# A change to a kernel

A Trainium2 kernel in Tile. Each change is traced through the code before it is run; then its result is given, and at the end why.

## The inputs

From the reference program:

~~~python
D_MODEL = 1024
BATCH = 1
SEQ = 256
DEPTH = 2
CTX_LEN = 256
GRID_W = 64
EPS = 1e-6
A_HEADS = 4
A_QK = 128
A_V = 256
A_WIDTH = A_HEADS * A_V
A_CHUNK = 64
F_BIAS_LO = 3.0
F_BIAS_HI = 6.0
B_HEADS = 8
B_QK = 64
B_V = 128
B_WIDTH = B_HEADS * B_V
B_QBLOCK = 128
ROPE_AXIS_DIM = B_QK // 2
ROPE_THETA = 10000.0
C_GROUPS = 4
C_GROUP_DIM = 256
C_WIDTH = C_GROUPS * C_GROUP_DIM
N_BRANCH = 3
COL_SIZES = (
    A_HEADS * A_QK, A_HEADS * A_QK, A_WIDTH, 4 * A_HEADS, A_WIDTH, A_WIDTH,
    B_HEADS * 2 * B_QK, B_HEADS * 2 * B_QK, B_WIDTH, B_WIDTH,
    C_WIDTH, C_WIDTH,
    N_BRANCH * D_MODEL,
)
D_IN = 2 * A_HEADS * A_QK + 3 * A_WIDTH + 4 * A_HEADS + 4 * B_HEADS * B_QK + 2 * B_WIDTH + 2 * C_WIDTH + N_BRANCH * D_MODEL
kernel_name = "hybrid_mlstm_diffattn_fourier_prefix_block"
_drawn_inputs = setup_inputs
def setup_inputs(seed: int = 0) -> dict:
    key = jax.random.key(seed)
    ks = jax.random.split(key, 24)
    f32 = jnp.float32
    nrm = lambda k, shape, s: jax.random.normal(k, shape, f32) * s
    f_base = jnp.linspace(F_BIAS_LO, F_BIAS_HI, A_HEADS, dtype=f32)
    zeros_h = jnp.zeros((A_HEADS,), f32)
    b_if = jnp.concatenate([zeros_h, f_base, zeros_h, f_base])[None, :] + nrm(ks[8], (DEPTH, 4 * A_HEADS), 0.1)
    return {
        "x": nrm(ks[0], (BATCH, SEQ, D_MODEL), 1.0),
        "c": nrm(ks[1], (BATCH, D_MODEL), 1.0),
        "ctx": nrm(ks[2], (BATCH, CTX_LEN, D_MODEL), 1.0),
        "c_ctx": nrm(ks[3], (D_MODEL,), 1.0),
        "norm_w": 1.0 + nrm(ks[4], (DEPTH, D_MODEL), 0.02),
        "w_ada": nrm(ks[5], (DEPTH, D_MODEL, 3 * D_MODEL), 0.5 * D_MODEL ** -0.5),
        "b_ada": nrm(ks[6], (DEPTH, 3 * D_MODEL), 0.02),
        "w_in": nrm(ks[7], (DEPTH, D_MODEL, D_IN), D_MODEL ** -0.5),
        "b_if": b_if,
        "a_norm_w": 1.0 + nrm(ks[9], (DEPTH, A_WIDTH), 0.02),
        "q_norm_w": 1.0 + nrm(ks[10], (DEPTH, B_QK), 0.02),
        "k_norm_w": 1.0 + nrm(ks[11], (DEPTH, B_QK), 0.02),
        "lambda_q1": nrm(ks[12], (DEPTH, B_QK), 0.1),
        "lambda_k1": nrm(ks[13], (DEPTH, B_QK), 0.1),
        "lambda_q2": nrm(ks[14], (DEPTH, B_QK), 0.1),
        "lambda_k2": nrm(ks[15], (DEPTH, B_QK), 0.1),
        "subln_w": 1.0 + nrm(ks[16], (DEPTH, B_V), 0.02),
        "w_a_out": nrm(ks[17], (DEPTH, A_WIDTH, D_MODEL), A_WIDTH ** -0.5),
        "w_b_out": nrm(ks[18], (DEPTH, B_WIDTH, D_MODEL), B_WIDTH ** -0.5),
        "w_c_out": nrm(ks[19], (DEPTH, C_WIDTH, D_MODEL), C_WIDTH ** -0.5),
        "w_out": nrm(ks[20], (DEPTH, D_MODEL, D_MODEL), D_MODEL ** -0.5),
    }
def setup_inputs(seed=0):
    import zlib
    import numpy as np
    out = dict(_drawn_inputs(seed))
    spreads = {}
    factors = {'norm_w': 8.0,
     'b_ada': 2.995,
     'a_norm_w': 8.0,
     'q_norm_w': 8.0,
     'k_norm_w': 8.0,
     'lambda_q1': 8.0,
     'lambda_k1': 6.671,
     'lambda_q2': 6.597,
     'lambda_k2': 8.0,
     'subln_w': 8.0}
    for name, (base, spread) in spreads.items():
        noise = np.random.default_rng([zlib.crc32(name.encode()), seed]).standard_normal(out[name].shape)
        drawn = base * np.exp(spread * noise) if base else spread * noise
        out[name] = jnp.asarray(drawn.astype(out[name].dtype))
    for name, factor in factors.items():
        out[name] = (out[name] * factor).astype(out[name].dtype)
    return out
~~~

## The kernel

This version passes the check below. Parts that the changes do not touch are left out, as marked.

~~~python
import math
from contextlib import ExitStack
import numpy as np
import concourse.bass as bass
import concourse.tile as tile
from concourse import mybir
from concourse._compat import with_exitstack
F32 = mybir.dt.float32
F32R = mybir.dt.float32r
ACTF = mybir.ActivationFunctionType
ALU = mybir.AluOpType
AX = mybir.AxisListType
# ... lines 13 to 16 left out
DEPTH = 2
KT = 8
O_AQ, O_AK, O_AV, O_AG, O_AO, O_AZ = 0, 512, 1024, 2048, 2064, 3088
O_BQ, O_BK, O_BV, O_BZ = 4112, 5136, 6160, 7184
O_CU, O_CZ, O_MG = 8208, 9232, 10256
NGEN = 28
# ... lines 23 to 28 stand in the diff
    if stream == 0:
        return [(o[0], 0, 256, 0), (o[1], 128 * o[1], 128, 256)]
    return [(o[0], 256, 256, 0), (o[1], 256, 256, 256), (o[2], 256, 256, 512), (o[3], 128 * o[3], 128, 768)]
def shape_constants():
# ... lines 33 to 38 left out
    rows = 256 // 64
    row = np.repeat(np.arange(rows, dtype=np.float32), 64)
    col = np.tile(np.arange(64, dtype=np.float32), rows)
    inv = (np.float32(10000.0) ** (-np.arange(0, 32, 2, dtype=np.float32) / np.float32(32))).astype(np.float32)
    ar = (row[:, None] * inv).astype(np.float32)
    ac = (col[:, None] * inv).astype(np.float32)
    cr, sr, cc, sc = np.cos(ar), np.sin(ar), np.cos(ac), np.sin(ac)
# ... lines 46 to 59 left out
def hybrid_kernel(ctx: ExitStack, tc: tile.TileContext, t):
    nc = tc.nc
    x_in, ctx_in, out = t["x"], t["ctx"], t["out"]
    const = ctx.enter_context(tc.tile_pool(name="const", bufs=1))
    wp = ctx.enter_context(tc.tile_pool(name="wp", bufs=1))
    gp = ctx.enter_context(tc.tile_pool(name="gp", bufs=1))
    sp = ctx.enter_context(tc.tile_pool(name="sp", bufs=1))
    pp = ctx.enter_context(tc.tile_pool(name="pp", bufs=1, space=PSUM))
# ... lines 68 to 73 stand in the diff
    def ctile(shape, dt, tag):
        return const.tile(shape, dt, tag=tag, name=nm(tag))
    def gen(shape, dt, name):
        return gp.tile(shape, dt, tag="g", name=nm(name), bufs=NGEN)
    def small(shape, tag, bufs=2, dt=F32):
        return sp.tile(shape, dt, tag=tag, name=nm(tag), bufs=bufs)
    def ps_main():
        return pp.tile([128, 512], F32, tag="pm", name=nm("pm"), bufs=MAINB)
    def ps_side():
        return pp.tile([128, 512], F32, tag="ps", name=nm("ps"), bufs=SIDEB)
    def ps_two():
        return pp.tile([128, 2, 512], F32, tag="p2", name=nm("p2"), bufs=TWOB)
    def f32(ap):
        return ap.bitcast(F32)
    def mm(o, a, b, start, stop):
        nc.tensor.matmul(out=o, lhsT=a, rhs=b, start=start, stop=stop)
    def split(src, hi, lo, scale=None):
        if scale is None:
            nc.scalar.copy(hi, src)
            nc.vector.tensor_tensor(lo, src, f32(hi), op=ALU.subtract)
        else:
            nc.scalar.activation(out=hi, in_=src, func=ACTF.Copy, scale=scale)
            nc.vector.scalar_tensor_tensor(lo, src, scale, f32(hi), op0=ALU.mult, op1=ALU.subtract)
# ... lines 97 to 101 left out
    selb = misc[:, 514:770].rearrange("p (j b) -> p j b", j=2)
# ... lines 103 to 108 left out
    xt = {}
    def load_x(i):
        xt[i] = gen([128, 1024], F32, "xt")
        src = ctx_in if i < 2 else x_in
        r0 = 128 * (i % 2)
# ... lines 114 to 158 left out
        nc.gpsimd.tensor_tensor(ss, ss, chalf.to_broadcast(shape), op=ALU.pow)
    def layer_params(l):
        p = {}
        lamt = gen([128, 4, 64], F32, "lamt")
        for i, n in enumerate(("lambda_q1", "lambda_k1", "lambda_q2", "lambda_k2")):
            nc.gpsimd.dma_start(out=lamt[:, i, :], in_=t[n][l:l + 1, :].to_broadcast([128, 64]))
        pr = gen([128, 2, 64], F32, "lampr")
        nc.vector.tensor_tensor(pr, lamt[:, 0:4:2, :], lamt[:, 1:4:2, :], op=ALU.mult)
        ls = small([128, 2], "lams", 1)
        nc.vector.tensor_reduce(ls, pr, axis=AX.X, op=ALU.add)
        nc.scalar.activation(out=ls, in_=ls, func=ACTF.Exp)
        nlam = small([128, 1], "nlam", 2)
        nc.vector.scalar_tensor_tensor(nlam, ls[:, 1:2], lam_init[l], ls[:, 0:1], op0=ALU.subtract, op1=ALU.subtract)
        p["nlam"] = nlam
        for i, n in enumerate(("q_norm_w", "k_norm_w")):
            wb = small([128, 64], f"wb{i}", 1)
            nc.gpsimd.dma_start(out=wb, in_=t[n][l:l + 1, :].to_broadcast([128, 64]))
            cw = small([128, 2, 64], f"cw{i}", 1)
            nc.vector.tensor_tensor(cw, ropet[:, :, 0:64], wb.unsqueeze(1).to_broadcast([128, 2, 64]), op=ALU.mult)
            sw = small([128, 2, 64], f"sw{i}", 1)
            wv = wb.rearrange("p (a h f) -> p a h f", a=2, h=2)
            rv = ropet[:, :, 64:128].rearrange("p t (a h f) -> p t a h f", a=2, h=2)
            sv = sw.rearrange("p t (a h f) -> p t a h f", a=2, h=2)
            for tt in range(2):
                for hh in range(2):
                    nc.vector.tensor_tensor(sv[:, tt, :, hh, :], rv[:, tt, :, hh, :], wv[:, :, 1 - hh, :], op=ALU.mult)
            p["qk"[i]] = (wb, cw, sw)
        bcol = small([128, 1], "bcol", 2)
        nc.vector.memset(bcol, 0.0)
        for src, dst in ((0, 0), (1, 64), (2, 32), (3, 96)):
            nc.gpsimd.dma_start(out=bcol[dst:dst + 4, :],
# ... lines 190 to 207 stand in the diff
            mm(ps[32 * g:32 * g + 32, :], sct[:, k, :], raws[k // 2][:, k % 2, :], k < 4, k >= 4 and g > 0)
        mm(ps[0:32, :], bsel, brow, False, True)
        nc.scalar.copy(dst, ps)
    abt = {}
    def ada_cols(l, piece, rows, pc):
        for b in range(4):
            blk = 4 * piece + b
            mm(pc[:, 2 * blk:2 * blk + 2], rows[:, 128 * b:128 * (b + 1)], sel, True, True)
    def ada_finish(l, pc):
        ab = small([128, 2, 8, 2], "ab", 2)
        pv = pc[:, 0:32].rearrange("p (w k j) -> p w k j", w=2, j=2)
        nc.vector.tensor_copy(ab[:, 1], pv[:, 0])
        nc.vector.scalar_tensor_tensor(ab[:, 0], pv[:, 1], 1.0, nwcol[:, l, :].unsqueeze(2).to_broadcast([128, 8, 2]),
                                       op0=ALU.add, op1=ALU.mult)
        abt[l] = ab
# ... lines 223 to 232 stand in the diff
            nc.vector.tensor_copy(acc[:, 8 * p:8 * p + 8], pc[:, 8 * p:8 * p + 8])
        ada_finish(l, acc)
    grow = {}
    def ada_gate_gen(l):
# ... lines 237 to 253 stand in the diff
    def norm_stats(xtile):
        junk = gen([128, 1024], F32, "junk")
        ss = small([128, 1], "nss", 4)
        nc.scalar.activation(out=junk, in_=xtile, func=ACTF.Square, accum_out=ss)
        rstd_of(ss, D, [128, 1])
        nc.vector.tensor_scalar(junk, xtile, ss, None, op0=ALU.mult)
        return junk
    def norm_apply(l, i, src, base):
        ab = abt[l]
        st = 0 if i < 2 else 1
# ... lines 264 to 272 stand in the diff
        for k in range(4):
            nc.tensor.transpose(v[:, k, :], xs[:, 128 * (4 * b + k):128 * (4 * b + k + 1)], ident)
        return v
    plan = []
    made = {}
    emitted = {"raw": 0, "split": 0}
    def emit_raw(i):
        r = wp.tile([128, 4, 256], F32, tag="raw", name=nm("raw"), bufs=RAWB)
        p, srcs = plan[i]
# ... lines 282 to 286 left out
    def emit_split(i):
        r = made[i]
        h = wp.tile([128, 4, 256], F32R, tag="wh", name=nm("wh"), bufs=WB)
# ... lines 290 to 307 stand in the diff
        plan.append((0, srcs))
        plan.append((1, srcs))
    def three(o, a, b, first, last):
        (ah, al), (bh, bl) = a, b
        mm(o, ah, bh, first, False)
        mm(o, ah, bl, False, False)
        mm(o, al, bh, False, last)
    def hslice(kt, t0, n):
        return hTh[:, kt, t0:t0 + n], hTl[:, kt, t0:t0 + n]
    def fm_chunk(rhs, evac, ntok):
        if isinstance(ntok, int):
            ntok = (ntok, ntok)
        shared = sum(ntok) <= 512
        if shared:
            b = ps_main()
            outs = [b[:, 0:ntok[0]], b[:, ntok[0]:ntok[0] + ntok[1]]]
        else:
            outs = [None, None]
        for p in range(2):
            wh, wl = next_piece()
            for u in range(2):
                if outs[u] is None:
                    outs[u] = ps_main()[:, 0:ntok[u]]
                for k in range(4):
# ... lines 332 to 358 stand in the diff
        rec = {"g": g, "due": clock[0], "done": False}
        side.append(rec)
        return rec
# ... lines 362 to 373 left out
    def run(g):
        for ns in g:
            tick(ns)
    def drain(recs):
        for r in recs:
            while not r["done"]:
                step(r)
    def hrhs(t0, n):
        return lambda u, kt: hslice(kt, t0, n)
    def hlhs(kt, i):
        return hTh[:, kt, 128 * i:128 * i + 128], hTl[:, kt, 128 * i:128 * i + 128]
    def layer(l, P):
        last = l == DEPTH - 1
        T0 = 256 if last else 0
        NTOK = 512 - T0
        TILES = [2, 3] if last else [0, 1, 2, 3]
        NTL = len(TILES)
        w_in = t["w_in"][l]
        ST = {}
# ... lines 393 to 411 left out
        def gates_side():
# ... lines 413 to 430 left out
            def cum(p, rev, o, src, init):
                n = src.shape[-1]
                if rev:
                    o, src = o[:, ::-1], src[:, ::-1]
                scan(o, cones[p, :].to_broadcast([32, n]), src, init, op0=ALU.mult, op1=ALU.add)
            for p, d in ((F, 0), (B, 1)):
                pc = {q[0]: q for q in a_parts(d, 0)}
                for st, t0, n, o in a_parts(d, 1):
                    init = 0.0
                    if st in pc:
                        _, c0, cn, co = pc[st]
# ... lines 442 to 461 left out
            ecol = small([128, 4, 64], "ecol", 1)
            for src, dst, ex in ((at, acol, False), (m, ecol, True)):
                ps = ps_side()
                v = ps[:, 0:256].rearrange("p (i c) -> p i c", c=64)
                for i in range(4):
                    nc.tensor.transpose(v[:, i, :], src[:, 128 * i:128 * i + 128], ident[0:64, 0:64])
                if ex:
                    nc.scalar.activation(out=dst, in_=v, func=ACTF.Exp, scale=-1.0)
                else:
                    nc.vector.tensor_copy(dst, v)
            ST["acol"], ST["ecol"] = acol, ecol
        def a_proj(h):
            s = {}
            vh = gen([128, 4, 258], F32R, "vh")
            vl = gen([128, 4, 258], F32R, "vl")
            s["v"] = (vh, vl)
            nc.scalar.copy(vh[:, :, 256:258], ones_pair.unsqueeze(1).to_broadcast([128, 4, 2]))
# ... lines 479 to 485 stand in the diff
            qkh = gen([128, 2, 512], F32R, "qkh")
            qkl = gen([128, 2, 512], F32R, "qkl")
            s["qk"] = (qkh, qkl)
            def ev(u, ps):
                if u == 0:
                    split(ps, qkh[:, 0, 0:NTOK], qkl[:, 0, 0:NTOK])
                else:
                    split(ps, qkh[:, 1, :], qkl[:, 1, :], scale=128.0 ** -0.5)
            def rhs(u, kt):
                return hslice(kt, T0, NTOK) if u == 0 else hslice(kt, 0, 512)
            yield from fm_chunk(rhs, ev, (NTOK, 512))
            ST[h] = s
            s["rec"] = launch(a_side(h))
            G = gen([128, 2, NTOK], F32, "Ga")
            to = gen([128, 2, NTOK], F32, "to")
            def evo(u, ps):
                nc.scalar.activation(out=to[:, u, :], in_=ps, func=ACTF.Tanh, scale=0.5)
            yield from fm_chunk(hrhs(T0, NTOK), evo, NTOK)
            def evz(u, ps):
                nc.scalar.activation(out=G[:, u, :], in_=ps, func=ACTF.Tanh, scale=0.5)
                nc.vector.scalar_tensor_tensor(G[:, u, :], G[:, u, :], 1.0, ps, op0=ALU.add, op1=ALU.mult)
                nc.vector.scalar_tensor_tensor(G[:, u, :], to[:, u, :], 1.0, G[:, u, :], op0=ALU.add, op1=ALU.mult)
            yield from fm_chunk(hrhs(T0, NTOK), evz, NTOK)
            s["G"] = G
        ones_pair = misc[:, 384:386]
        def a_side(h):
            s = ST[h]
            (qkh, qkl), (vh, vl) = s["qk"], s["v"]
            while "acol" not in ST:
                yield 1000
            acol, ecol, dR = ST["acol"], ST["ecol"], ST["dR"]
            def load_R(z, d):
                Rt = gen([128, 896], F32, "Rb")
                o, n = (0, 384) if z == 0 else (384, 896)
# ... lines 520 to 526 stand in the diff
                ps = ps_side()
                three(ps[:, 0:NTOK], (qkh[:, 1, 128 * j:128 * j + 128], qkl[:, 1, 128 * j:128 * j + 128]),
                      (qkh[:, 0, 0:NTOK], qkl[:, 0, 0:NTOK]), True, True)
                nc.scalar.copy(S[j // 2][:, j % 2, T0:512], ps[:, 0:NTOK])
                if j in TILES:
                    c = 128 * j - T0
                    nc.vector.tensor_tensor(Sd[:, j], ps[:, c:c + 128].unsqueeze(1).to_broadcast([128, 2, 128]), mask,
                                            op=ALU.mult)
# ... lines 535 to 547 stand in the diff
                nc.scalar.activation(out=R[:, 0:n], in_=R[:, 0:n], func=ACTF.Exp)
                where = {}
                for st, t0, w, o in parts:
                    for b in range(t0 // 128, (t0 + w) // 128):
                        where[st, b] = o + 128 * b - t0
                    cuts = sorted({t0, t0 + w} | {c for c in (128 * st, 128 * st + 128) if t0 <= c <= t0 + w})
                    for c0, c1 in zip(cuts, cuts[1:]):
                        src = Sd[:, st, d, :] if c0 == 128 * st else S[st // 2][:, st % 2, c0:c1]
                        r = R[:, o + c0 - t0:o + c1 - t0]
# ... lines 557 to 585 stand in the diff
                nc.scalar.activation(out=junk, in_=H[:, i, :], func=ACTF.Square, accum_out=hs[:, i:i + 1])
            i0 = TILES[0]
            rstd_of(hs[:, i0:4], 256, [128, NTL])
            for i in TILES:
                nc.vector.tensor_scalar(H[:, i, :], H[:, i, :], hs[:, i:i + 1], None, op0=ALU.mult)
            while "G" not in s:
                yield 2500
            yield 5000
            for dh in range(2):
                ps = ps_side()
                for q, i in enumerate(TILES):
                    nc.tensor.transpose(ps[:, 128 * q:128 * q + 128], H[:, i, 128 * dh:128 * dh + 128], ident)
                g = s["G"][:, dh, :]
                b = 8 * l + 2 * h + dh
                nc.vector.scalar_tensor_tensor(g, ps[:, 0:NTOK], awcol[:, b:b + 1], g, op0=ALU.mult, op1=ALU.mult)
                yield 1500
            ST["ya"][h] = s["G"]
        def b_proj(g):
# ... lines 604 to 613 left out
            def evv(a, pr, ps):
# ... lines 615 to 627 left out
        def rope(X, nt, wts, has_ctx):
# ... lines 629 to 633 left out
            tmp = gen([128, 2, 256], F32, "rtmp")
# ... lines 635 to 644 left out
        def b_side(g):
# ... lines 646 to 648 left out
            st = small([128, 32], "bst", 2)
# ... lines 650 to 678 left out
            def softmax(hd, i, p2, n):
                c0 = 4 * i + 2 * hd
                mx = small([128, 2], "mx", 2)
                nc.vector.tensor_reduce(mx, p2[:, :, 0:n], axis=AX.X, op=ALU.max)
                nc.vector.tensor_tensor(mx, mx, qsc[:, 1, c0:c0 + 2], op=ALU.mult)
                Pt = gen([128, 2, 512], F32, "Pt")
                ll = small([128, 2], "ll", 2)
                for m_ in range(2):
                    nc.scalar.activation(out=Pt[:, m_, 0:n], in_=p2[:, m_, 0:n], func=ACTF.Exp,
                                         scale=qsc[:, 0, c0 + m_:c0 + m_ + 1], bias=mx[:, m_:m_ + 1],
                                         accum_out=ll[:, m_:m_ + 1])
                nc.vector.reciprocal(ll, ll)
                nc.vector.tensor_tensor(ll[:, 1:2], ll[:, 1:2], P["nlam"], op=ALU.mult)
                nc.vector.tensor_scalar(Pt[:, 1, 0:n], Pt[:, 1, 0:n], ll[:, 1:2], None, op0=ALU.mult)
                nc.vector.scalar_tensor_tensor(Pt[:, 0, 0:n], Pt[:, 0, 0:n], ll[:, 0:1], Pt[:, 1, 0:n],
                                               op0=ALU.mult, op1=ALU.add)
                return Pt
            def w_transpose(Pt, n):
                ps = ps_side()
                for k in range(n // 128):
                    nc.tensor.transpose(ps[:, 128 * k:128 * k + 128], Pt[:, 0, 128 * k:128 * k + 128], ident)
                W = gen([128, 2, 512], F32R, "W")
                split(ps[:, 0:n], W[:, 0, 0:n], W[:, 1, 0:n])
                return W
            def pv(hd, i, W, n):
                ps = ps_side()
                nk = n // 128
                for k in range(nk):
                    for z in range(2):
                        mm(ps[:, 0:256], W[:, z, 128 * k:128 * k + 128], vt[hd][:, k, :], k == 0 and z == 0,
                           k == nk - 1 and z == 1)
                o = O[:, i, hd, :]
# ... lines 711 to 726 stand in the diff
                    p2 = ps_two()
                    for z, (a, b) in enumerate(((0, 0), (0, 1), (1, 0))):
# ... lines 729 to 740 stand in the diff
            nc.vector.tensor_tensor(ov, ov, os_.unsqueeze(2).to_broadcast([128, NTL * 2, 128]), op=ALU.mult)
            while "G" not in s:
                yield 2500
            yield 2000
            for hd in range(2):
                ps = ps_side()
                for i in range(NTL):
                    nc.tensor.transpose(ps[:, 128 * i:128 * i + 128], O[:, i, hd, :], ident)
                gg = s["G"][:, hd, :]
                nc.vector.scalar_tensor_tensor(gg, ps[:, 0:NTOK], slcol[:, l:l + 1], gg, op0=ALU.mult, op1=ALU.mult)
                yield 1500
            ST["yb"][g] = s["G"]
# ... lines 753 to 768 left out
        def c_side(g):
# ... lines 770 to 793 left out
            for eh in range(2):
# ... lines 795 to 805 left out
                nc.scalar.copy(Qs, pq[1])
                nc.vector.tensor_tensor(Y[:, :, 0:129], pq[0], Qs, op=ALU.subtract)
                nc.vector.tensor_tensor(Y[:, :, 255:128:-1], pq[0][:, :, 1:128], Qs[:, :, 1:128], op=ALU.add)
                gg = s["G"][:, eh, :].rearrange("p (s m) -> p s m", s=ns)
                nc.vector.tensor_tensor(gg, Y, gg, op=ALU.mult)
                yield 3000
            ST["yc"][g] = s["G"]
        yacc = {}
        def merge(br, key, first, final):
            ys = {}
            def split_y(q):
                ys[q] = (gen([128, 2, NTOK], F32R, "yh"), gen([128, 2, NTOK], F32R, "yl"))
                split(ST[key].pop(q), ys[q][0], ys[q][1])
            for dd in range(4):
                tt = gen([128, 2, NTOK], F32, "mt")
# ... lines 821 to 828 stand in the diff
                if final:
                    yfin[dd] = (gen([128, 2, NTOK], F32R, "yfh"), gen([128, 2, NTOK], F32R, "yfl"))
                def evz(u, ps, tt=tt, dd=dd):
                    if first:
                        nc.vector.scalar_tensor_tensor(yacc[dd][:, u, :], tt[:, u, :], 1.0, ps, op0=ALU.add, op1=ALU.mult)
                        return
                    nc.vector.scalar_tensor_tensor(tt[:, u, :], tt[:, u, :], 1.0, ps, op0=ALU.add, op1=ALU.mult)
                    nc.vector.tensor_tensor(yacc[dd][:, u, :], yacc[dd][:, u, :], tt[:, u, :], op=ALU.add)
                    if final:
                        split(yacc[dd][:, u, :], yfin[dd][0][:, u, :], yfin[dd][1][:, u, :])
                def rhs(u, kt):
                    yh, yl = ys[kt // 2]
                    return yh[:, kt % 2, :], yl[:, kt % 2, :]
                yield from fm_chunk(rhs, evz, NTOK)
# ... lines 843 to 849 stand in the diff
                return yh[:, kt % 2, c:c + 128], yl[:, kt % 2, c:c + 128]
# ... lines 851 to 877 stand in the diff
        for kind, i in order[l]:
            if kind == "A":
                wcols(w, (O_AV + 256 * i, 256))
                wcols(w, (O_AQ + 128 * i, 128), (O_AK + 128 * i, 128))
                wcols(w, (O_AO + 256 * i, 256))
                wcols(w, (O_AZ + 256 * i, 256))
            elif kind == "B":
                for o in (O_BQ, O_BK, O_BV, O_BZ):
                    wcols(w, (o + 256 * i, 256))
            elif kind == "C":
                for o in (O_CU, O_CZ):
                    wcols(w, (o + 256 * i, 256))
            elif kind == "M":
                wx = t[("w_a_out", "w_b_out", "w_c_out")[i]][l]
                for dd in range(4):
# ... lines 893 to 931 stand in the diff
            run(L["a_proj"](i))
        elif kind == "B":
            run(L["b_proj"](i))
        elif kind == "C":
            run(L["c_proj"](i))
        elif kind == "M":
            if i == 0:
                drain([ST[h]["rec"] for h in range(4)])
            else:
                drain([ST["bc"[i - 1], g]["rec"] for g in range(4)])
# ... lines 942 to 966 stand in the diff
        if (kind, i) == ("M", 2):
            recs.append(launch(ada_gate_gen(1)))
        if kind == "W":
            drain(recs)
        do(L, kind, i)
_INS = ["x", "c", "ctx", "c_ctx", "norm_w", "w_ada", "b_ada", "w_in", "b_if", "a_norm_w", "q_norm_w", "k_norm_w",
        "lambda_q1", "lambda_k1", "lambda_q2", "lambda_k2", "subln_w", "w_a_out", "w_b_out", "w_c_out", "w_out"]
def kernel(**inputs):
    import concourse.bacc as bacc
    from concourse.bass_utils import run_bass_kernel_spmd
# ... lines 977 to 980 left out
    for n, a in given.items():
# ... lines 982 to 988 left out
~~~

## The check

Each version is built for the chip and then run in the instruction-level simulator with its race detector on. The run must end, and the outputs must be finite and agree with the reference within bounds. A version can fail by a data race, a semaphore race, a deadlock, NaN or inf, wrong values, a read of memory that it has not written, or a refusal by the build. The simulator fills memory that was never written with NaN and refuses most reads of bytes that still belong to an earlier tile. Tile gives a tile its slot at its first write; tiles of one tag take their slots in the order in which the code first writes them, while other ready work may be reordered; a deadlock over slots is found when the kernel is built.

## Change 1, to the kernel above

~~~diff
--- before.py
+++ after.py
@@ -23,6 +23,8 @@
 MAINB, TWOB, SIDEB = 2, 2, 2
 RAWB, WB = 4, 3
 ACTIVE = 2
+AD = ((4000, 1500), (2500, 1200))
+BD = ((1500, 1200, 1300, 1300), (1500, 1200, 1300, 1300))
 S_ORDER = ((0, 1, 2, 3), (1, 0, 3, 2))
 def a_parts(d, stream):
     o = S_ORDER[d]
@@ -68,6 +70,7 @@
     dp = ctx.enter_context(tc.tile_pool(name="dp", bufs=1, space=DRAM))
     ctx.enter_context(tc.manual_schedule())
     uid = [0]
+    normers = []
     def nm(s):
         uid[0] += 1
         return f"{s}_{uid[0]}"
@@ -190,18 +193,19 @@
                                 in_=t["b_if"][l, 4 * src:4 * src + 4].rearrange("(a o) -> a o", o=1))
         p["bcol"] = bcol
         return p
-    def ada_rows(l, piece):
+    def ada_rows(l, piece, dma):
+        brow = gen([32, 512], F32, "brow")
+        nc.vector.memset(brow, 0.0)
+        nc.gpsimd.dma_start(out=brow[0:1, :], in_=t["b_ada"][l:l + 1, 512 * piece:512 * (piece + 1)])
         raws = []
         for q in range(4):
             r = gen([128, 2, 512], F32, "adaw")
-            nc.sync.dma_start(out=r, in_=t["w_ada"][l, 256 * q:256 * (q + 1), 512 * piece:512 * (piece + 1)]
-                              .rearrange("(k p) f -> p k f", p=128))
+            dma(out=r, in_=t["w_ada"][l, 256 * q:256 * (q + 1), 512 * piece:512 * (piece + 1)]
+                .rearrange("(k p) f -> p k f", p=128))
             raws.append(r)
-        return raws
-    def ada_mm(l, piece, raws, dst):
-        brow = gen([32, 512], F32, "brow")
-        nc.vector.memset(brow, 0.0)
-        nc.gpsimd.dma_start(out=brow[0:1, :], in_=t["b_ada"][l:l + 1, 512 * piece:512 * (piece + 1)])
+        return raws, brow
+    def ada_mm(rows, dst):
+        raws, brow = rows
         ps = ps_side()
         for k in range(KT):
             g = k % 4
@@ -223,10 +227,10 @@
     def ada_gen(l, pieces):
         acc = small([128, 32], "adac", 1)
         for p in pieces:
-            raws = ada_rows(l, p)
-            yield 8000
+            raws = ada_rows(l, p, nc.gpsimd.dma_start)
+            yield 12000
             rows = gen([128, 512], F32, "adar")
-            ada_mm(l, p, raws, rows)
+            ada_mm(raws, rows)
             yield 2500
             pc = ps_side()
             ada_cols(l, p, rows, pc)
@@ -237,17 +241,15 @@
         rg = gen([128, 1024], F32, "grow")
         grow[l] = rg
         for p in (4, 5):
-            raws = ada_rows(l, p)
-            yield 8000
-            ada_mm(l, p, raws, rg[:, 512 * (p - 4):512 * (p - 3)])
+            raws = ada_rows(l, p, nc.gpsimd.dma_start)
+            yield 12000
+            ada_mm(raws, rg[:, 512 * (p - 4):512 * (p - 3)])
             yield 2500
-    def gate_bc(l, c0, streams):
-        gb = small([128, 2, 256], "gb", 1)
+    def gate_bc(l, c0, stm):
+        gb = small([128, 256], "gb", 2)
         ps = ps_side()
-        for j in streams:
-            mm(ps[:, 256 * j:256 * j + 256], selb[:, j, :], grow[l][:, c0:c0 + 256], True, True)
-        lo = streams[0]
-        nc.scalar.copy(gb[:, lo:2, :], ps[:, 256 * lo:512].rearrange("p (j f) -> p j f", f=256))
+        mm(ps[:, 0:256], selb[:, stm, :], grow[l][:, c0:c0 + 256], True, True)
+        nc.scalar.copy(gb, ps[:, 0:256])
         return gb
     hTh = const.tile([128, KT, 512], F32R, tag="hTh", name="hTh")
     hTl = const.tile([128, KT, 512], F32R, tag="hTl", name="hTl")
@@ -264,9 +266,16 @@
         tmp = gen([128, 4, 128], F32, "ntmp")
         for k in range(4):
             kk = base + k
-            nc.vector.tensor_scalar(tmp[:, k, :], src[:, k, :], ab[:, 0, kk, st:st + 1], ab[:, 1, kk, st:st + 1],
-                                    op0=ALU.mult, op1=ALU.add)
-        split(tmp, hTh[:, base:base + 4, 128 * i:128 * i + 128], hTl[:, base:base + 4, 128 * i:128 * i + 128])
+            if k == 0:
+                nc.scalar.activation(out=tmp[:, k, :], in_=src[:, k, :], func=ACTF.Identity,
+                                     scale=ab[:, 0, kk, st:st + 1], bias=ab[:, 1, kk, st:st + 1])
+            else:
+                nc.vector.tensor_scalar(tmp[:, k, :], src[:, k, :], ab[:, 0, kk, st:st + 1], ab[:, 1, kk, st:st + 1],
+                                        op0=ALU.mult, op1=ALU.add)
+        hi = hTh[:, base:base + 4, 128 * i:128 * i + 128]
+        nc.scalar.copy(hi, tmp)
+        return lambda: nc.vector.tensor_tensor(hTl[:, base:base + 4, 128 * i:128 * i + 128], tmp, f32(hi),
+                                               op=ALU.subtract)
     def transpose_half(xs, b):
         ps = ps_side()
         v = ps.rearrange("p (k n) -> p k n", k=4)
@@ -290,18 +299,18 @@
         lo = wp.tile([128, 4, 256], F32R, tag="wl", name=nm("wl"), bufs=WB)
         split(r, h, lo)
         made[i] = (h, lo)
-    def prefetch(i):
-        while emitted["split"] < min(i + WB, len(plan)):
+    def prefetch(i, held):
+        while emitted["split"] < min(i + WB - held, len(plan)):
             while emitted["raw"] < min(emitted["split"] + RAWB, len(plan)):
                 emit_raw(emitted["raw"])
                 emitted["raw"] += 1
             emit_split(emitted["split"])
             emitted["split"] += 1
     cursor = [0]
-    def next_piece():
+    def next_piece(held=0):
         i = cursor[0]
         cursor[0] += 1
-        prefetch(i)
+        prefetch(i, held)
         return made.pop(i)
     def wcols(w, *cols):
         srcs = [(w[:, c:c + n], n) for c, n in cols]
@@ -332,27 +341,39 @@
                     three(outs[u], (wh[:, k, 128 * u:128 * u + 128], wl[:, k, 128 * u:128 * u + 128]),
                           rhs(u, 4 * p + k), p == 0 and k == 0 and not (shared and u == 1),
                           p == 1 and k == 3 and (u == 1 or not shared))
+                    if k < 3:
+                        yield 3 * (ntok[u] / 2.4 + 3)
                 if p == 1 and not shared:
                     evac(u, outs[u])
-                yield 12 * (ntok[u] / 2.4 + 3)
+                yield 3 * (ntok[u] / 2.4 + 3)
         if shared:
             for u in range(2):
                 evac(u, outs[u])
-    def tm_chunk(lhs, tiles, evac):
+    def tm_chunk(lhs, tiles, evac, by_pair=False, between=None):
         pairs = [tiles[i:i + 2] for i in range(0, len(tiles), 2)]
         outs = [None] * len(pairs)
-        for p in range(2):
-            wh, wl = next_piece()
-            for a, pr in enumerate(pairs):
-                if outs[a] is None:
-                    outs[a] = ps_main().rearrange("p (t f) -> p t f", t=2)
-                for b, i in enumerate(pr):
-                    for k in range(4):
-                        three(outs[a][:, b, :], lhs(4 * p + k, i), (wh[:, k, :], wl[:, k, :]),
-                              p == 0 and k == 0 and b == 0, p == 1 and k == 3 and b == len(pr) - 1)
-                    if p == 1 and b == len(pr) - 1:
+        w = {}
+        if by_pair:
+            w = {p: next_piece(p) for p in range(2)}
+            todo = [(p, a) for a in range(len(pairs)) for p in range(2)]
+        else:
+            todo = [(p, a) for p in range(2) for a in range(len(pairs))]
+        for q, (p, a) in enumerate(todo):
+            if between and q == 2:
+                drain(between)
+            if p not in w:
+                w[p] = next_piece()
+            wh, wl = w[p]
+            pr = pairs[a]
+            if outs[a] is None:
+                outs[a] = ps_main().rearrange("p (t f) -> p t f", t=2)
+            for b, i in enumerate(pr):
+                for k in range(4):
+                    three(outs[a][:, b, :], lhs(4 * p + k, i), (wh[:, k, :], wl[:, k, :]),
+                          p == 0 and k == 0 and b == 0, p == 1 and k == 3 and b == len(pr) - 1)
+                    if k == 3 and p == 1 and b == len(pr) - 1:
                         evac(a, pr, outs[a])
-                    yield 12 * 115
+                    yield 3 * 110
     side = []
     clock = [0.0]
     def launch(g):
@@ -479,7 +500,10 @@
             nc.scalar.copy(vl[:, :, 256:258], zero128[:, 0:2].unsqueeze(1).to_broadcast([128, 4, 2]))
             def evv(a, pr, ps):
                 split(ps, vh[:, pr[0]:pr[0] + 2, 0:256], vl[:, pr[0]:pr[0] + 2, 0:256])
-            yield from tm_chunk(hlhs, [0, 1, 2, 3], evv)
+            if l and h == 0:
+                yield from tm_chunk(hlhs, [0, 1, 2, 3], evv, by_pair=True, between=normers)
+            else:
+                yield from tm_chunk(hlhs, [0, 1, 2, 3], evv)
             if h == 0:
                 yield from gates_main()
                 launch(gates_side())
@@ -520,7 +544,7 @@
                 nc.gpsimd.dma_start(out=Rt[:, 0:n], in_=dR[4 * d + h:4 * d + h + 1, o:o + n].to_broadcast([128, n]))
                 return Rt
             units = [(z, d) for z in ((1,) if last else (0, 1)) for d in range(2)]
-            Rn = load_R(*units[0])
+            Rn = {0: load_R(*units[0])}
             S = [gen([128, 2, 512], F32, "S") for _ in range(2)]
             Sd = gen([128, 4, 2, 128], F32, "Sd")
             for j in range(4):
@@ -535,13 +559,14 @@
                 yield 2000
             H = gen([128, 4, 256], F32, "H")
             rr = small([128, 2, 4, 1], "rr", 2)
-            for ui, (z, d) in enumerate(units):
+            def weigh(ui):
+                z, d = units[ui]
                 parts = a_parts(d, z)
                 n = (384, 896)[z]
                 col = 32 * d + h
-                R = Rn
+                R = Rn.pop(ui)
                 if ui + 1 < len(units):
-                    Rn = load_R(*units[ui + 1])
+                    Rn[ui + 1] = load_R(*units[ui + 1])
                 for st, t0, w, o in parts:
                     nc.vector.tensor_scalar(R[:, o:o + w], R[:, o:o + w], acol[:, st, col:col + 1], 0.0,
                                             op0=ALU.add, op1=ALU.min)
@@ -557,29 +582,36 @@
                         nc.vector.tensor_tensor(r, r, src, op=ALU.mult)
                 Ah, Al = gen([128, 896], F32R, "Ah"), gen([128, 896], F32R, "Al")
                 split(R[:, 0:n], Ah[:, 0:n], Al[:, 0:n])
-                yield 5000
-                den = small([128, 4, 1], "den", 2)
-                tiles = (2 * z, 2 * z + 1)
-                pss = []
-                for i in tiles:
-                    ps = ps_side()
-                    ss = [q[0] for q in parts if (q[0], i) in where]
-                    for q, st in enumerate(ss):
-                        o = where[st, i]
-                        three(ps[:, 0:258], (Ah[:, o:o + 128], Al[:, o:o + 128]), (vh[:, st, :], vl[:, st, :]),
-                              q == 0, q == len(ss) - 1)
-                    pss.append(ps)
-                for i, ps in zip(tiles, pss):
-                    r = rr[:, d, i, :]
-                    nc.vector.tensor_copy(den[:, i, :], ps[:, 256:257])
-                    nc.vector.scalar_tensor_tensor(r, den[:, i, :], -1.0, den[:, i, :], op0=ALU.mult, op1=ALU.max)
-                    nc.vector.tensor_tensor(r, r, ecol[:, i, col:col + 1], op=ALU.max)
-                    nc.vector.reciprocal(r, r)
-                    if d == 0:
-                        nc.scalar.activation(out=H[:, i, :], in_=ps[:, 0:256], func=ACTF.Copy, scale=r)
-                    else:
-                        nc.vector.scalar_tensor_tensor(H[:, i, :], ps[:, 0:256], r, H[:, i, :], op0=ALU.mult, op1=ALU.add)
-                yield 2500
+                return Ah, Al, where
+            def weighted_sum(ui, Ah, Al, where, i):
+                z, d = units[ui]
+                col = 32 * d + h
+                ps = ps_side()
+                ss = [q[0] for q in a_parts(d, z) if (q[0], i) in where]
+                for q, st in enumerate(ss):
+                    o = where[st, i]
+                    three(ps[:, 0:258], (Ah[:, o:o + 128], Al[:, o:o + 128]), (vh[:, st, :], vl[:, st, :]),
+                          q == 0, q == len(ss) - 1)
+                r = rr[:, d, i, :]
+                nc.vector.tensor_copy(den[:, i, :], ps[:, 256:257])
+                nc.vector.scalar_tensor_tensor(r, den[:, i, :], -1.0, den[:, i, :], op0=ALU.mult, op1=ALU.max)
+                nc.vector.tensor_tensor(r, r, ecol[:, i, col:col + 1], op=ALU.max)
+                nc.vector.reciprocal(r, r)
+                if d == 0:
+                    nc.scalar.activation(out=H[:, i, :], in_=ps[:, 0:256], func=ACTF.Copy, scale=r)
+                else:
+                    nc.vector.scalar_tensor_tensor(H[:, i, :], ps[:, 0:256], r, H[:, i, :], op0=ALU.mult, op1=ALU.add)
+            den = small([128, 4, 1], "den", 2)
+            nxt = weigh(0)
+            yield AD[l][0]
+            for ui in range(len(units)):
+                now = nxt
+                if ui + 1 < len(units):
+                    nxt = weigh(ui + 1)
+                    yield AD[l][0]
+                for i in (2 * units[ui][0], 2 * units[ui][0] + 1):
+                    weighted_sum(ui, *now, i)
+                    yield AD[l][1]
             hs = small([128, 4], "hs", 2)
             junk = small([128, 256], "junk", 1)
             for i in TILES:
@@ -711,16 +743,21 @@
                 nc.scalar.copy(o, ps[:, 0:128])
                 nc.vector.tensor_tensor(o, o, ps[:, 128:256], op=ALU.add)
                 nc.scalar.activation(out=junk, in_=o, func=ACTF.Square, accum_out=os_[:, 2 * i + hd:2 * i + hd + 1])
-            prev = None
             items = [(hd, i) for hd in range(2) for i in range(NTL)]
-            for it in items + [None]:
+            pend = []
+            LAG = 2
+            for it in items + [None] * LAG:
+                cur = None
                 if it is not None and it[1] == 0:
                     hd = it[0]
                     kT = qk_transpose(K, 4, 512, "kT")
+                    yield BD[l][0]
                     qT = qk_transpose(Q, NTL, NTOK, "qT")
-                    yield 2500
-                if prev is not None:
-                    W = w_transpose(prev[2], prev[3])
+                    yield BD[l][0]
+                if len(pend) == LAG or it is None and pend:
+                    cur = pend.pop(0)
+                    W = w_transpose(cur[2], cur[3])
+                    yield BD[l][1]
                 if it is not None:
                     hd, i = it
                     n = 256 if TILES[i] < 2 else 512
@@ -729,12 +766,11 @@
                         for m_ in range(2):
                             r = slice(64 * m_, 64 * m_ + 64)
                             mm(p2[:, m_, 0:n], qT[r, a, 128 * i:128 * i + 128], kT[r, b, 0:n], z == 0, z == 2)
-                if prev is not None:
-                    pv(prev[0], prev[1], W, prev[3])
-                if it is not None:
-                    Pt = softmax(hd, i, p2, n)
-                    prev = (hd, i, Pt, n)
-                yield 2500
+                    pend.append((hd, i, softmax(hd, i, p2, n), n))
+                    yield BD[l][2]
+                if cur is not None:
+                    pv(cur[0], cur[1], W, cur[3])
+                    yield BD[l][3]
             rstd_of(os_, 128, [128, NTL * 2])
             yield 4000
             ov = O.rearrange("p t h f -> p (t h) f")
@@ -821,8 +857,8 @@
                 def evm(u, ps, tt=tt):
                     nc.scalar.activation(out=tt[:, u, :], in_=ps, func=ACTF.Tanh, scale=0.5)
                 for q, ns in enumerate(fm_chunk(hrhs(T0, NTOK), evm, NTOK)):
-                    if dd == 0:
-                        split_y(q)
+                    if dd == 0 and q % 3 == 0 and q < 12:
+                        split_y(q // 3)
                     yield ns
                 if first:
                     yacc[dd] = gen([128, 2, NTOK], F32, "yacc")
@@ -843,7 +879,7 @@
         yfin = {}
         ST["ya"], ST["yb"], ST["yc"] = {}, {}, {}
         xn = {}
-        def w_out_main():
+        def w_out_main(after):
             def lhs(kt, i):
                 yh, yl = yfin[kt // 2]
                 c = 128 * i - T0
@@ -851,27 +887,27 @@
             if not last:
                 for i in TILES:
                     xn[i] = gen([128, 1024], F32, "xn")
-            for cc in range(4):
+            for stm, cc in [(a, b) for a in ((1,) if last else (0, 1)) for b in range(4)]:
                 c0 = 256 * cc
-                gb = gate_bc(l, c0, (1,) if last else (0, 1))
+                gb = gate_bc(l, c0, stm)
+                tl = (2 * stm, 2 * stm + 1)
                 if not last:
-                    xr = gen([128, 4, 256], F32, "xr")
-                    for i in range(4):
-                        src = ctx_in if i < 2 else x_in
-                        r0 = 128 * (i % 2)
-                        nc.scalar.dma_start(out=xr[:, i, :], in_=src[0, r0:r0 + 128, c0:c0 + 256])
+                    xr = gen([128, 2, 256], F32, "xr")
+                    nc.scalar.dma_start(out=xr, in_=(ctx_in, x_in)[stm][0, :, c0:c0 + 256]
+                                        .rearrange("(b p) f -> p b f", p=128))
                 def ev(a, pr, ps):
-                    stt = 1 if last else a
                     tmp = gen([128, 2, 256], F32, "wtmp")
-                    nc.vector.tensor_tensor(tmp, ps, gb[:, stt, :].unsqueeze(1).to_broadcast([128, 2, 256]), op=ALU.mult)
+                    nc.vector.tensor_tensor(tmp, ps, gb.unsqueeze(1).to_broadcast([128, 2, 256]), op=ALU.mult)
                     for b, i in enumerate(pr):
-                        res = xt[i][:, c0:c0 + 256] if last else xr[:, i, :]
+                        res = xt[i][:, c0:c0 + 256] if last else xr[:, b, :]
                         dst = tmp[:, b, :] if last else xn[i][:, c0:c0 + 256]
                         nc.vector.tensor_tensor(dst, tmp[:, b, :], res, op=ALU.add)
                     if last:
                         for b, i in enumerate(pr):
                             nc.sync.dma_start(out=out[0, 128 * (i - 2):128 * (i - 1), c0:c0 + 256], in_=tmp[:, b, :])
-                yield from tm_chunk(lhs, TILES, ev)
+                yield from tm_chunk(lhs, tl, ev)
+                if cc == 3 and after:
+                    after(stm)
         return dict(a_proj=a_proj, b_proj=b_proj, c_proj=c_proj, merge=merge, w_out=w_out_main, ST=ST, xn=xn)
     def plan_layer(l):
         w = t["w_in"][l]
@@ -893,39 +929,40 @@
                     wcols(w, (O_MG + 1024 * i + 256 * dd, 256))
                     wcols(wx, (256 * dd, 256))
             elif kind == "W":
-                for cc in range(4):
-                    wcols(t["w_out"][l], (256 * cc, 256))
+                for cc in range(4 if l == DEPTH - 1 else 8):
+                    wcols(t["w_out"][l], (256 * (cc % 4), 256))
     base = [("A", 0), ("A", 1), ("A", 2), ("A", 3), ("B", 0), ("M", 0), ("B", 1), ("B", 2), ("B", 3),
             ("C", 0), ("C", 1), ("C", 2), ("C", 3), ("M", 1), ("M", 2), ("W", 0)]
     order = [base, base]
     for l in range(DEPTH):
         plan_layer(l)
-    raws = {p: ada_rows(0, p) for p in (2, 3)}
-    xs = {}
+    raws = {p: ada_rows(0, p, nc.sync.dma_start) for p in (2, 3, 0)}
     xT = {}
     for i in range(4):
-        xs[i] = norm_stats(xt[i])
+        xs = norm_stats(xt[i])
         xt[i] = None
         xT[i] = gen([128, 8, 128], F32, "xT")
         for b in range(2):
-            v = transpose_half(xs[i], b)
-            nc.scalar.copy(xT[i][:, 4 * b:4 * b + 4, :], v)
+            nc.scalar.copy(xT[i][:, 4 * b:4 * b + 4, :], transpose_half(xs, b))
+    raws[1] = ada_rows(0, 1, nc.sync.dma_start)
+    P = layer_params(0)
     acc0 = small([128, 32], "adac", 1)
     for p in (2, 3, 0, 1):
         rows = gen([128, 512], F32, "adar")
-        ada_mm(0, p, raws.pop(p), rows)
-        if p >= 2:
-            raws[p - 2] = ada_rows(0, p - 2)
+        ada_mm(raws.pop(p), rows)
         pc = ps_side()
         ada_cols(0, p, rows, pc)
         nc.vector.tensor_copy(acc0[:, 8 * p:8 * p + 8], pc[:, 8 * p:8 * p + 8])
     ada_finish(0, acc0)
-    P = layer_params(0)
+    prev = None
     for i in range(4):
         for b in range(2):
-            norm_apply(0, i, xT[i][:, 4 * b:4 * b + 4, :], 4 * b)
+            f = norm_apply(0, i, xT[i][:, 4 * b:4 * b + 4, :], 4 * b)
+            if prev:
+                prev()
+            prev = f
+    prev()
     L = layer(0, P)
-    ST = L["ST"]
     def do(L, kind, i):
         ST = L["ST"]
         if kind == "A":
@@ -942,25 +979,41 @@
             mo = L["morder"]
             run(L["merge"](i, ("ya", "yb", "yc")[i], mo.index(i) == 0, mo.index(i) == 2))
         else:
-            run(L["w_out"]())
+            run(L["w_out"](L.get("after")))
+    def next_norm(stm):
+        xn = L["xn"]
+        tl = (2 * stm, 2 * stm + 1)
+        def g():
+            xs = {}
+            for i in tl:
+                xs[i] = norm_stats(xn[i])
+            yield 2500 if stm == 0 else 0
+            prev = None
+            for i in tl:
+                for b in range(2):
+                    f = norm_apply(1, i, transpose_half(xs[i], b), 4 * b)
+                    if prev:
+                        prev()
+                    prev = f
+                    yield 600 if stm == 0 else 0
+            prev()
+        normers.append(launch(g()))
+    L["after"] = next_norm
     L["morder"] = [0, 1, 2]
     recs = []
+    P1 = None
     for kind, i in order[0]:
         if (kind, i) == ("M", 2):
             recs.append(launch(ada_gate_gen(0)))
             recs.append(launch(ada_gen(1, (2, 3, 0, 1))))
         if kind == "W":
             drain(recs)
+            P1 = layer_params(1)
         do(L, kind, i)
-    P = layer_params(1)
-    for i in range(4):
-        xs = norm_stats(L["xn"][i])
-        for b in range(2):
-            v = transpose_half(xs, b)
-            norm_apply(1, i, v, 4 * b)
-        if i >= 2:
-            xt[i] = L["xn"][i]
-    L = layer(1, P)
+    drain(normers[:1])
+    for i in (2, 3):
+        xt[i] = L["xn"][i]
+    L = layer(1, P1)
     L["morder"] = [0, 1, 2]
     recs = []
     for kind, i in order[1]:
~~~

### Trace

1. Hunks in order.
 - AD and BD: yield constants. `normers = []`: a list at kernel scope.
 - `ada_rows` takes `dma` and now makes `brow` (tag g); `ada_mm(rows, dst)` unpacks it.
 - `ada_gen` and `ada_gate_gen` use the gpsimd queue. `gate_bc`: one stream, gb [128,256], bufs 2.
 - `norm_apply`: k==0 moves to ScalarE, and the lo subtract comes back as a lambda.
 - `prefetch`/`next_piece`: `held`. `fm_chunk`: a yield per k. `tm_chunk`: `by_pair` and `between`.
 - `a_proj`: by_pair for layer 1, head 0. `a_side`: split into `weigh` and `weighted_sum`, with `den` hoisted.
 - `b_side`: LAG 2. `merge`: split_y at q = 0, 3, 6, 9.
 - `w_out_main`: stream outer, cc inner, an `after` hook; the plan holds 8 W chunks in layer 0.
 - Startup reordered; `next_norm`; `layer_params(1)` moved before W.

2. Startup slots of tag g (28). Live at first: xt 4, then `raws` for p = 2, 3, 0, each 4 adaw + 1 brow, so 15; total 19. Trip i=0 adds junk and xT, 21; then xt[0] and junk end. After i=3: xT 4 + 15 = 19. `raws[1]` brings 24; `lamt` and `pr` bring 26, and both end within `layer_params`. `rows` fits as well. The count stays under 28. Each `raws.pop(p)` has a key: 2, 3, 0, 1 were all made.

3. `brow`: is it initialised before the matmul? `nc.vector.memset(brow, 0.0)` and the row-0 DMA stand in `ada_rows`, which runs before `ada_mm` reads it. Tile orders the memset, the DMA and the matmul through the tile. The adaw load is F32 to F32, so either DMA queue may carry it.

4. `norm_apply`. `activation(... Identity, scale=ab[...], bias=ab[...])` has two [128,1] fp32 operands and computes scale*in+bias, equal to the mult/add of the other k. The Trainium skill's ScalarE page allows per-partition pointer scale and bias and PSUM input. The lambda: does it bind late? Each call has its own frame, so `tmp`, `hi`, `base` and `i` belong to that call. At startup f for (0,0) is run after the call for (0,1), and the last by the trailing `prev()`. The same holds in `next_norm`. All 8 startup lo pieces and all 4 per normer are written.

5. `transpose_half` in a ps_side bank: v is fully read by four ops inside `norm_apply`; the deferred subtract reads only SBUF `tmp`. No bank is held over a yield.

6. `held`. by_pair: next_piece(0) at i splits up to i+3, three slots (WB=3). next_piece(1) at i+1: the bound is (i+1)+3-1 = i+3, so nothing new is split, and piece i keeps its slot. The next chunk takes i+2 and splits up to i+5; pieces i and i+1 had all their matmuls emitted before. This closes the suspicion of a slot cycle.

7. by_pair order: todo = (0,0),(1,0),(0,1),(1,1). Start flag at p==0,k==0,b==0 of each pair's bank; stop at p==1,k==3 of the last b. Pair 0 sums all eight kt in one bank, then evacuates; pair 1 likewise. The b==1 half has no start: its bits were cleared by the bank-wide first_mm, so its first matmul overwrites. At q==2 `drain(between)` finishes the normers before pair 1 reads tiles 2, 3. Pair 0 reads tiles 0, 1, written under `drain(normers[:1])`. Could drain re-enter a running generator? The main generator is advanced between ticks, so no side generator is executing then.

8. `next_norm`. `xn = L["xn"]` is evaluated at call time, inside layer 0's W, before L is rebound. abt[1] comes from `ada_gen(1...)`, drained by `drain(recs)` before W. `after(stm)` fires after cc==3's evacuations, so xn of that stream is complete. hTh is overwritten after layer 0's last reader was emitted, since W reads yfin only. Layer 1's dict has no "after", and `L.get` gives None.

9. W. Pieces: layer 0 consumes 2 streams x 4 cc = 8 chunks, and the plan has 8 with `cc % 4`; the last layer has 4 and 4. tl=(0,1) gives one pair, one bank. xr [128,2,256] takes rows 128b+p; `xr[:, b, :]` matches tile 2*stm+b. In the last layer lhs has c = 128*2-256 = 0, then 128. gb has two buffers and its reader is the same chunk's ev.

10. `weigh`. Rn: weigh(0) pops 0 and loads 1; weigh(1) pops 1 and loads 2; weigh(3) loads none. No yield remains in it, so it is a plain function. H: unit d=0 writes each tile before d=1 adds, since weighted_sum runs in ui order. `den` is assigned before the first weighted_sum call. It has 2 buffers per head, as rr has. Per head live at most: vh, vl, S 2, Sd, Rb 2, Ah/Al 4, H, G = 13, against 11 before. By the yields, a head's main work is about 42 us and its units 4 x 4000 + 8 x 1500 = 28 us plus S and tail, so two heads at full width together are unlikely. The scheduler lines are left out.

11. LAG. Layer 0: eight items. Trip 0: pend 0 to 1. Trip 1: to 2. Trip 2: pop item 0, transpose, scores, append item 2, pv item 0. The two None trips pop items 6 and 7. Layer 1 has four items, the same tail. pv uses `cur[0]`, not the rebound hd. At most two pending Pt and one W live: one Pt more per side. Every p2 is read by softmax before a yield, so TWOB=2 suffices.

12. fm_chunk yields 4 per (p,u), 16 per chunk; q%3==0 and q<12 gives split_y(0..3), all before the second chunk's rhs reads ys. Interleaved side matmuls use other banks, so the open main group keeps its bits.

13. Slots at M2 with both ada generators. ys 8, yacc 4, mt 1, first yfin pair 2 = 15; adaw 8, brow 2, grow 1, adar 1 = 12; total 27 of 28, tight. Later the gate generator ends (two pieces at 14.5 us), and each dd frees a yacc. By dd=3 the count is about 8+8+1+1 plus at most 7. Queue cycle? C sides were drained first, and they have no pow that could wait behind the gpsimd loads.

14. `layer_params(1)` before W: wb, cw, sw are single buffers, and layer 0's rope reads were emitted in B, before M1's drain. The rewrite waits on those, without a cycle.

15. No fault is found. The riskiest new access is layer 1's read of hT tiles 2 and 3 in pair 1, closed by `if between and q == 2: drain(between)`. Remaining doubt is tag g's slot count in the A and B phases, where some lines are left out. Forecast: the version should pass.

Verdict before the run: it passes the check (chance of passing: 81 in 100).

### Result

The version passed the check.

## Why change 1 passed

A near version deadlocked:

~~~text
DeadlockException: Deadlock detected!
Tile wh_1389_9320 (needed by I-9322, InstTensorCopy from kernel.py::95) is waiting for a slot of tag 'wh' of pool 'wp' (bufs=3); all of that tag's slots are held by wh_1376_9245, wh_1380_9276, wh_1386_9314.
If the tiles on a line above must be live at the same time, raise bufs= for their tag or give some of them another tag.
  line 1038, in kernel: with tile.TileContext(nc) as tc:
~~~

From that version to this one:

~~~diff
--- before.py
+++ after.py
@@ -300,6 +300,6 @@
         split(r, h, lo)
         made[i] = (h, lo)
-    def prefetch(i):
-        while emitted["split"] < min(i + WB, len(plan)):
+    def prefetch(i, held):
+        while emitted["split"] < min(i + WB - held, len(plan)):
             while emitted["raw"] < min(emitted["split"] + RAWB, len(plan)):
                 emit_raw(emitted["raw"])
@@ -308,8 +308,8 @@
             emitted["split"] += 1
     cursor = [0]
-    def next_piece():
+    def next_piece(held=0):
         i = cursor[0]
         cursor[0] += 1
-        prefetch(i)
+        prefetch(i, held)
         return made.pop(i)
     def wcols(w, *cols):
@@ -355,5 +355,5 @@
         w = {}
         if by_pair:
-            w = {p: next_piece() for p in range(2)}
+            w = {p: next_piece(p) for p in range(2)}
             todo = [(p, a) for a in range(len(pairs)) for p in range(2)]
         else:
~~~

The easiest place to break was the weight slots in the `by_pair` chunk. `WB` is 3, so tag `wh` has three slots. Piece i is read at (0,0) and again at (0,1), so it must outlive the second `next_piece` call.

With `held=0` that second call has the bound (i+1)+3 = i+4. Piece i+3 would then be split while i, i+1 and i+2 hold all three slots. That is the near version: `wh_1389_9320` waits, with three holders named, and the needing InstTensorCopy is likely `nc.scalar.copy(hi, src)` in `split`.

A slot wait alone need not be a cycle. Here the last read of piece i, at (0,1), likely lies behind that copy. It follows `drain(between)` and reads hT columns that `norm_apply` writes with `nc.scalar.copy(hi, tmp)`, queued later on ScalarE, whose order `tc.manual_schedule()` fixes as written. The message names only the slots, not this link.

The second `next_piece(p)` call passes held=1, and `min(i + WB - held, len(plan))` gives i+3, so nothing new is split. The next chunk asks only after all readers of i and i+1 were emitted. The rule of three slots comes from the code and the message.

On a chip. No chip run of this version is shown, and a pass in the simulator leaves that open.

The trace in hindsight. The forecast was right. Step 6 decided it: with held it finds "the bound is (i+1)+3-1 = i+3, so nothing new is split", which is the line the near version lacked. Three details are wrong, none of them deciding. Step 5 says that the deferred subtract reads only `tmp`, but it also reads `f32(hi)`, which is in SBUF as well. Step 10 gives `den` and `rr` two buffers per head, but each head makes one tile of each, and the two slots of each tag are shared by all heads. Its 13 tiles at most also leave out `to`, which is live beside `G` until the second `evz` call has read it. Step 15 put the greatest risk on the hT read behind `drain(between)`; the run settles that too. Step 13's 27 is its first-`yfin` count; one trip later its own figures would give 8+3+4+1+12 = 28 if both generators still held theirs, still no more than `NGEN`. Steps 10 and 13 rested on the unprinted scheduler lines; the pass settles their slot doubts for this schedule.

To carry over. When a loop is reordered so that several prefetched tiles are fetched before the first is consumed, recompute the prefetch bound at every fetch against the slot count. Then check whether the last reader of the held tile depends on work queued behind the copy that wants its slot.
